# A change to a kernel

A Trainium2 kernel in Tile. Each change is traced through the code before it is run; then its result is given, and at the end why.

## The inputs

From the reference program:

~~~python
D_MODEL = 1024
BATCH = 1
SEQ = 512
DEPTH = 2
HEAD_DIM = 64
MIX_WIDTH = D_MODEL
FOX_HEADS = MIX_WIDTH // (4 * HEAD_DIM)
MOBA_HEADS = MIX_WIDTH // (4 * HEAD_DIM)
RWKV_HEADS = MIX_WIDTH // (2 * HEAD_DIM)
FOX_WIDTH = FOX_HEADS * HEAD_DIM
MOBA_WIDTH = MOBA_HEADS * HEAD_DIM
RWKV_WIDTH = RWKV_HEADS * HEAD_DIM
RWKV_DECAY_LORA = 64
RWKV_ICLR_LORA = 64
RWKV_GATE_LORA = 160
RWKV_GN_EPS = 64e-5
FOX_IN = 3 * FOX_WIDTH + FOX_HEADS
MOBA_IN = 3 * MOBA_WIDTH
RWKV_IN = 3 * RWKV_WIDTH + RWKV_DECAY_LORA + RWKV_ICLR_LORA + RWKV_GATE_LORA
IN_WIDTH = FOX_IN + MOBA_IN + RWKV_IN
FOX_QBLOCK = 128
MOBA_BLOCK = 256
MOBA_TOPK = 3
MOBA_QCHUNK = 32
ROPE_THETA = 500000.0
ROPE_DIM = HEAD_DIM // 4
FFN_DIM = 2816
MEM_LEN = 256
XATTN_HEADS = 4
XATTN_HEAD_DIM = 128
XATTN_WIDTH = XATTN_HEADS * XATTN_HEAD_DIM
NORM_EPS = 1e-6
kernel_name = 'hybrid_fox_rwkv7_moba_macaron'
~~~

The reference program's inputs, by name, type and shape:

~~~text
x: float32 [1, 512, 1024]
mem: float32 [1, 256, 1024]
positions: int32 [1, 512]
ffn1_norm: float32 [2, 1024]
ffn1_w_in: float32 [2, 1024, 5632]
ffn1_w_out: float32 [2, 2816, 1024]
mix_norm: float32 [2, 1024]
mix_w_in: float32 [2, 1024, 3364]
mix_w_out: float32 [2, 1024, 1024]
fox_f_bias: float32 [2, 4]
fox_q_gain: float32 [2, 64]
fox_k_gain: float32 [2, 64]
moba_q_gain: float32 [2, 64]
moba_k_gain: float32 [2, 64]
rwkv_mu: float32 [2, 1824]
rwkv_w0: float32 [2, 512]
rwkv_w2: float32 [2, 64, 512]
rwkv_a0: float32 [2, 512]
rwkv_a2: float32 [2, 64, 512]
rwkv_g2: float32 [2, 160, 512]
rwkv_k_k: float32 [2, 512]
rwkv_k_a: float32 [2, 512]
rwkv_r_k: float32 [2, 8, 64]
rwkv_ln_w: float32 [2, 512]
rwkv_ln_b: float32 [2, 512]
xattn_norm: float32 [2, 1024]
xattn_mem_norm: float32 [2, 1024]
xattn_w_q: float32 [2, 1024, 512]
xattn_w_kv: float32 [2, 1024, 1024]
xattn_q_gain: float32 [2, 128]
xattn_k_gain: float32 [2, 128]
xattn_w_out: float32 [2, 512, 1024]
ffn2_norm: float32 [2, 1024]
ffn2_w_in: float32 [2, 1024, 5632]
ffn2_w_out: float32 [2, 2816, 1024]
~~~

## The kernel

This version passes the check below. Parts that the changes do not touch are left out, as marked.

~~~python
import numpy as np
import concourse.bass as bass
from concourse import mybir
from concourse.masks import make_identity
F32 = mybir.dt.float32
F32R = mybir.dt.float32r
BF16 = mybir.dt.bfloat16
I32 = mybir.dt.int32
AF = mybir.ActivationFunctionType
ALU = mybir.AluOpType
AX = mybir.AxisListType
PSUM = bass.MemoryType.PSUM
P = 128
D = 1024
KC = D // P
# ... lines 16 to 21 stand in the diff
Z_LO = Z_R + 3 * 512
DECAY = float(np.exp(-0.5))
GN_EPS = 64e-5
# ... lines 25 to 39 left out
H = (slice(0, 64), slice(64, 128))
def c3(ap):
    return ap.rearrange("p (c t) -> p c t", c=8)
def f32(ap):
    return ap.bitcast(F32)
class TagPool:
    def __init__(self, pool, bufs):
        self.pool, self.bufs = pool, bufs
    def tile(self, shape, dtype, name, tag):
        return self.pool.tile(shape, dtype, name=name, tag=tag, bufs=self.bufs.get(tag, 1))
class Trunk:
    def __init__(self, tc, ins, out):
        self.tc, self.nc, self.ins, self.out = tc, tc.nc, ins, out
    def load_raw(self, src, kc, cols, dst=None, off=0):
# ... lines 54 to 58 left out
    def split(self, v, gain=None):
        nc = self.nc
        a, n = v.shape[1], v.shape[2]
        hi = self.wpool.tile([P, 1024], F32R, name="whi", tag="whi")
        lo = self.wpool.tile([P, 1024], F32R, name="wlo", tag="wlo")
# ... lines 64 to 69 left out
        mm = self.nc.tensor.matmul
        mm(ps, lh, rh, start=start, stop=False)
        mm(ps, lh, rl, start=False, stop=False)
        mm(ps, ll, rh, start=False, stop=stop)
    def setup(self, const):
        nc, ins = self.nc, self.ins
        self.ident = const.tile([P, P], F32, name="ident")
# ... lines 77 to 90 left out
    def load_params(self, pool, pspool):
        nc, ins = self.nc, self.ins
        n = self.nparam
        for l in range(DEPTH):
            st = pool.tile([P, P], F32, name="pstage", tag="pstage")
            nc.gpsimd.memset(st, 1.0)
            for name, o in self.poff.items():
                ap = ins[name][l]
                if len(ap.shape) == 2:
                    ap = ap.rearrange("a b -> (a b)")
                w = ap.shape[0]
                full = w // P
                if full:
# ... lines 104 to 109 stand in the diff
    def par(self, name, l, i=0):
        o = self.poff[name] + i
        return self.params[:, l, o:o + 1]
    def load_x(self, pool, pspool):
        nc = self.nc
        xin = self.ins['x'][0]
        toks = []
        for t in range(NT):
            xt = pool.tile([P, D], F32, name="xtok", tag="xtok")
# ... lines 119 to 123 left out
        ps = pspool.tile([P, 512], F32, name="psx", tag="st")
# ... lines 125 to 127 left out
    def norm_begin(self, name, l, pool):
        self.nrm = (name, l, pool)
        self.xh = self.xg.tile([P, KC, S], F32R, name="xh", tag="xh")
        self.xl = self.xg.tile([P, KC, S], F32R, name="xl", tag="xl")
        self.sqacc = pool.tile([P, S], F32, name="sqacc", tag="sqacc")
    def norm_chunk(self, m, pspool):
        nc = self.nc
        name, l, pool = self.nrm
        g = self.par(name, l, m)
        xm = self.x[:, m, :]
        nc.scalar.activation(self.xh[:, m, :], xm, AF.Copy, scale=g)
        nc.vector.scalar_tensor_tensor(self.xl[:, m, :], xm, g, f32(self.xh[:, m, :]), op0=ALU.mult, op1=ALU.subtract)
        if m == 0:
            nc.scalar.activation(self.sqacc, xm, AF.Square)
            return
        sq = pool.tile([P, S], F32, name="sq", tag="sq")
        nc.scalar.activation(sq, xm, AF.Square)
        if m < KC - 1:
            nc.gpsimd.tensor_tensor(self.sqacc, self.sqacc, sq, op=ALU.add)
            return
        ps = pspool.tile([P, 512], F32, name="psx", tag="st")
        for t in range(NT):
            c = slice(t * P, (t + 1) * P)
            nc.tensor.matmul(ps[:, t:t + 1], self.sqacc[:, c], self.ones[:, :1], start=True, stop=False)
            nc.tensor.matmul(ps[:, t:t + 1], sq[:, c], self.ones[:, :1], start=False, stop=True)
        ms = self.small.tile([P, NT], F32, name="ms", tag="ms")
        nc.vector.tensor_scalar(ms, ps[:, :NT], 1.0 / D, EPS, op0=ALU.mult, op1=ALU.add)
        self.rs = self.small.tile([P, NT], F32, name="rs", tag="rs")
        self.rsqrt(self.rs, ms)
        psb = pspool.tile([P, 512], F32, name="psx", tag="st")
        for t in range(NT):
            nc.tensor.transpose(psb[:, t * P:(t + 1) * P], self.rs[:, t:t + 1].to_broadcast([P, P]), self.ident)
        self.rsb = self.small.tile([P, S], F32, name="rsb", tag="rsb")
        nc.scalar.activation(self.rsb, psb, AF.Copy)
    def rsqrt(self, out, in_):
        self.nc.gpsimd.tensor_tensor(out, in_, self.mhalf.to_broadcast(list(in_.shape)), op=ALU.pow)
    def project_out(self, pspool, chunks, w, coef, after=None):
        nc = self.nc
        kc = w.shape[0] // P
        for u in range(4):
            raw = self.load_raw(w[:, u * 256:(u + 1) * 256], kc, 256)
            for j in range(2):
                m = 2 * u + j
                wh, wl = self.split(raw[:, :, j * P:(j + 1) * P])
                ps = pspool.tile([P, 512], F32, name="acc", tag="acc")
                for i, (k, h, lo) in enumerate(chunks):
                    self.three(ps, wh[:, k, :], wl[:, k, :], h, lo, i == 0, i == kc - 1)
                xm = self.x[:, m, :]
                nc.vector.scalar_tensor_tensor(xm, ps, coef, xm, op0=ALU.mult, op1=ALU.add)
                if after is not None:
                    after(m)
    def ffn(self, ap, sp, hpool, l, which, nxt):
        nc = self.nc
        w_in, w_out = self.ins[which + '_w_in'][l], self.ins[which + '_w_out'][l]
        xh, xl, rsb = self.xh, self.xl, self.rsb
        after = None
        for first, nu in ((0, 4), (4, 4), (8, 3)):
            chunks = []
            for u in range(first, first + nu):
                raws = [self.load_raw(w_in[:, o + u * 256:o + (u + 1) * 256], KC, 256) for o in (0, FF)]
                for j in range(2):
# ... lines 189 to 191 left out
                        ps = ap.tile([P, 512], F32, name="acc", tag="acc")
# ... lines 193 to 205 left out
                    chunks.append((len(chunks), th, tl))
            if first == 8:
                if nxt is None:
                    def after(m):
                        self.store_chunk(sp, hpool, m)
                else:
# ... lines 212 to 217 stand in the diff
        ps = pspool.tile([P, 512], F32, name="psx", tag="st")
        for t in range(NT):
            nc.tensor.transpose(ps[:, t * P:(t + 1) * P], self.x[:, m, t * P:(t + 1) * P], self.ident)
        o = pool.tile([P, S], F32, name="o", tag="g")
# ... lines 222 to 224 left out
    def make_masks(self, const, tmp):
# ... lines 226 to 242 left out
        t1 = tmp.tile([P, 64], F32, name="lmask1", tag="lmask1", bufs=1)
# ... lines 244 to 261 left out
        self.identb = const.tile([P, P], BF16, name="identb")
        nc.vector.tensor_copy(self.identb, self.ident)
        self.maskb = const.tile([P, P], BF16, name="maskb")
# ... lines 265 to 273 left out
        for sc in self.scP:
            self.nc.gpsimd.dma_start(sc.rearrange("h c s t -> (h c s t)").rearrange("(p n) -> p n", p=P), z)
    def derive_params(self, const):
        nc = self.nc
        d = self.dpar = const.tile([P, DEPTH, 13], F32, name="dpar")
        for l in range(DEPTH):
            for o, name in ((0, 'rwkv_w0'), (4, 'rwkv_a0')):
                nc.vector.tensor_scalar(d[:, l, o:o + 4], self.params[:, l, self.poff[name]:self.poff[name] + 4], 0.5, None,
# ... lines 282 to 289 stand in the diff
        nc.scalar.dma_start(pi, self.ins['positions'][0].rearrange("(t p) -> t p", p=P))
        pf = pool.tile([NT, P], F32, name="posf", tag="posf")
        nc.vector.tensor_copy(pf, pi)
        ps = pspool.tile([P, 512], F32, name="psx", tag="st")
        nc.tensor.transpose(ps[:, :NT], pf, self.ident[:NT, :NT])
        pos = pool.tile([P, NT], F32, name="pos", tag="pos")
# ... lines 296 to 303 left out
        src = ang
        for c in PI_PARTS:
            nc.vector.scalar_tensor_tensor(r[:, 0], k, -c, src, op0=ALU.mult, op1=ALU.add)
            src = r[:, 0]
        nc.vector.tensor_scalar(r[:, 1], r[:, 0], TWO_PI / 4, None, op0=ALU.add)
# ... lines 309 to 316 stand in the diff
            self.three(ps[:m], wh[:, k, :], wl[:, k, :], self.xh[:, k, :], self.xl[:, k, :], k == 0, k == KC - 1)
        return ps
    def shift(self, ps, m, mu, out):
        nc = self.nc
        z = self.rw.tile([P, S + 1], F32, name="zt", tag="zt")
        nc.gpsimd.memset(z[:m, 0:1], 0.0)
# ... lines 323 to 329 stand in the diff
        rawb = self.wpool.tile([P, KC * 256], F32, name="wraw", tag="wraw")[:, :KC * 36].rearrange("p (k n) -> p k n", k=KC)
        nc.sync.dma_start(rawb[:, :, 0:32], w[:, Z_LO + 256:Z_LO + 288].rearrange("(k p) n -> p k n", p=P))
        nc.sync.dma_start(rawb[:, :, 32:36], w[:, 768:772].rearrange("(k p) n -> p k n", p=P))
        self.tw = rw.tile([P, S], F32, name="tw", tag="tw")
        ps = self.zproj(ap, *self.split(raw[:, :, 0:P]), P)
        self.shift(ps, P, self.par('rwkv_mu', l, 12), self.tw)
        nc.scalar.activation(self.tw[0:64], self.tw[0:64], AF.Tanh)
        self.gs = []
        for i, m in ((0, P), (1, 32)):
            g = rw.tile([P, S], F32, name=f"gs{i}", tag=f"gs{i}")
            if i == 0:
# ... lines 341 to 352 stand in the diff
            nc.scalar.dma_start(fb[32:36, :], self.ins['fox_f_bias'][l].unsqueeze(1))
# ... lines 354 to 360 stand in the diff
        nc.vector.tensor_copy(f, pf[:, :16])
        e = rw.tile([P, 16], F32, name="fe", tag="fe")
        nc.vector.scalar_tensor_tensor(e, f, -1.0, f, op0=ALU.mult, op1=ALU.min)
        nc.scalar.activation(e, e, AF.Exp)
        q = rw.tile([P, 16], F32, name="fq", tag="fq")
# ... lines 366 to 368 left out
        t2 = rw.tile([P, 16], F32, name="ft", tag="ft")
        nc.vector.tensor_tensor(t2, e, e, op=ALU.mult)
        nc.vector.tensor_scalar(q, t2, 1.0 / 15, None, op0=ALU.mult)
        for d in (13, 11, 9, 7, 5, 3):
            nc.vector.scalar_tensor_tensor(q, q, 1.0 / d, t2, op0=ALU.add, op1=ALU.mult)
# ... lines 374 to 390 stand in the diff
        for i, nm in ((1, "k"), (0, "r"), (2, "v")):
            raw = self.load_raw(w[:, Z_R + i * 512 + hp * P:Z_R + i * 512 + hp * P + P], KC, P)
            pz = self.zproj(ap, *self.split(raw), P)
            out = rw.tile([P, S], F32, name="z" + nm, tag="z" + nm)
            self.shift(pz, P, self.par('rwkv_mu', l, 4 * i + hp), out)
            krv.append(out)
        return krv
    def rwkv_scaled(self, l, hp, krv, rp):
        nc, rw = self.nc, self.rw
        mm, tr = nc.tensor.matmul, nc.tensor.transpose
        ch = slice(hp * P, hp * P + P)
        k, r, v = krv
        st = {"v": v}
        def ps():
            return rp.tile([P, 512], F32, name="el", tag="el")
# ... lines 406 to 411 left out
        sq = e()
        nc.scalar.activation(sq, k, AF.Square, scale=kkg)
# ... lines 414 to 422 left out
        nc.scalar.activation(ld, pw, AF.Tanh, scale=0.5, bias=self.dpar[:, l, hp:hp + 1])
# ... lines 424 to 430 left out
        nc.scalar.activation(Di, L, AF.Exp, scale=-1.0)
        DC = st["DC"] = rw.tile([P, 8, 1], F32, name="DC", tag="DC")
# ... lines 433 to 436 left out
        nc.scalar.activation(a, pa, AF.Tanh, scale=0.5, bias=self.dpar[:, l, 4 + hp:5 + hp])
# ... lines 438 to 450 left out
        E = st["E"] = rw.tile([P, 8, 2, 64], F32, name="E", tag="E")
        B = st["B"] = rw.tile([P, 8, 2, 64], F32, name="B", tag="B")
# ... lines 453 to 458 left out
        R = st["R"] = rw.tile([P, 8, 64], F32, name="R", tag="R")
# ... lines 460 to 462 left out
        mm(pbn, self.blk, r, start=True, stop=True)
        nc.vector.tensor_tensor(v, v, pbn, op=ALU.mult)
        return st
    def rwkv_inverse(self, l, hp, st, rp):
        nc, rw = self.nc, self.rw
        mm, tr = nc.tensor.matmul, nc.tensor.transpose
        E, B, R, DC = st["E"], st["B"], st["R"], st["DC"]
        def ps(c=8):
            return rp.tile([P, 512], F32, name="t1", tag="t1").rearrange("p (c t) -> p c t", c=c)
# ... lines 472 to 477 left out
        scA, scP = self.scA[hp % 2], self.scP[hp % 2]
        for h in range(2):
            nc.sync.dma_start(scA[h].rearrange("c s t -> s c t"), G[H[h], h])
        A = rw.tile([64, 16, 16], F32, name="A16", tag="A16")
        for q in range(4):
# ... lines 483 to 489 stand in the diff
            nc.vector.tensor_tensor(tmp[:, 0:u, 0:n], A[:, 0:u, u:u + 1].to_broadcast([64, u, n]),
                                    I[:, u:u + 1, u:16].to_broadcast([64, u, n]), op=ALU.mult)
            nc.vector.tensor_tensor(I[:, 0:u, u:16], I[:, 0:u, u:16], tmp[:, 0:u, 0:n], op=ALU.subtract)
        for q in range(4):
            d = slice(16 * q, 16 * q + 16)
            nc.sync.dma_start(scP.rearrange("h c s t -> (h c) s t")[:, d, d], I[d])
        Pf = st["Pf"] = rw.tile([P, 8, 64], F32, name="Pf", tag="Pf")
# ... lines 497 to 499 left out
        N = st["N"] = rw.tile([P, 2, 8, 64], F32, name="N", tag="N")
# ... lines 501 to 506 left out
        nc.gpsimd.tensor_tensor(B2, B2, DC.to_broadcast([P, 8, P]), op=ALU.mult)
        BT = st["BT"] = rw.tile([P, 8, P], F32, name="BT", tag="BT")
        self.rwkv_rows(BT, B, ps)
        KV = st["KV"] = rw.tile([P, 8, P], F32, name="KV", tag="KV")
# ... lines 511 to 516 left out
        X = st["X"] = rw.tile([P, 8, 64], F32, name="X", tag="X")
        nc.scalar.activation(X, px, AF.Copy)
        def tk():
            return rw.tile([P, 8, 64], F32, name="tk1", tag="tk1")
# ... lines 521 to 547 left out
        nc.vector.tensor_tensor(Pf, Pf, p2, op=ALU.subtract)
        p4 = ps(16)
        V2 = rw.tile([P, 8, 32], F32, name="V2", tag="V2")
# ... lines 551 to 567 left out
    def rwkv_states(self, l, hp, st, rp):
        nc, rw = self.nc, self.rw
        mm, tr = nc.tensor.matmul, nc.tensor.transpose
        R, DC, N, BT, KV, X, Pf, bv = (st[n] for n in ("R", "DC", "N", "BT", "KV", "X", "Pf", "v"))
# ... lines 572 to 575 left out
        def ps(c=8):
            return rp.tile([P, 512], F32, name="t2", tag="t2").rearrange("p (c t) -> p c t", c=c)
        def tk():
            return rw.tile([P, 8, 64], F32, name="tk2", tag="tk2")
# ... lines 580 to 592 left out
        nc.gpsimd.tensor_tensor(Ac, self.id64.unsqueeze(1).to_broadcast([P, 8, 64]), DC.to_broadcast([P, 8, 64]), op=ALU.mult)
# ... lines 594 to 614 left out
        sm = rw.tile([P, 2, 2, NT], F32, name="sm", tag="sm")
# ... lines 616 to 628 left out
        nc.vector.tensor_reduce(var, y2, axis=AX.X, op=ALU.add)
        nc.vector.tensor_scalar(var, var, 1.0 / 64, GN_EPS, op0=ALU.mult, op1=ALU.add)
        self.rsqrt(var, var)
        nc.vector.tensor_tensor(yc, yc, var.unsqueeze(2).to_broadcast([P, 8, 64]), op=ALU.mult)
# ... lines 633 to 639 stand in the diff
        mm(pgt, g2[:, 0, :], self.gs[0], start=True, stop=False)
        mm(pgt, g2[0:32, 1, :], self.gs[1][0:32], start=False, stop=True)
        nc.vector.tensor_tensor(out, out, pgt, op=ALU.mult)
    def ztok(self, w, col, us, ap, sink):
        for u in us:
            raw = self.load_raw(w[:, col + u * 256:col + (u + 1) * 256], KC, 256)
            parts = [self.split(raw[:, 4 * i:4 * i + 4, :]) for i in range(2)]
            pss = [ap.tile([P, 512], F32, name="acc", tag="acc") for _ in range(2)]
            for t in range(NT):
                o = pss[t // 2][:, (t % 2) * 256:(t % 2) * 256 + 256]
                for i, (wh, wl) in enumerate(parts):
                    for kk in range(4):
                        k = 4 * i + kk
                        a, b = self.xh[:, k, t * P:(t + 1) * P], self.xl[:, k, t * P:(t + 1) * P]
                        mm = self.nc.tensor.matmul
                        mm(o, a, wh[:, kk, :], start=k == 0, stop=False)
                        mm(o, b, wh[:, kk, :], start=False, stop=False)
# ... lines 657 to 689 stand in the diff
        nc.vector.tensor_reduce(mx, sp[:, :, :n], axis=AX.X, op=ALU.max)
        nc.vector.tensor_scalar(mx, mx, -scale, None, op0=ALU.mult)
        p = at.tile([P, 2, S], F32, name="p", tag="p")
        sm = at.tile([P, 2], F32, name="sm", tag="sm")
        for h in range(2):
# ... lines 695 to 755 stand in the diff
        self.rsqrt(ms, ms)
        for k in range(0, KC, 2):
            ps = bp.tile([P, 512], F32, name="acc", tag="acc")
# ... lines 759 to 761 left out
            for i in range(2):
                g = self.par('xattn_mem_norm', l, k + i)
                src = ps[:, i * 256:(i + 1) * 256]
# ... lines 765 to 767 left out
        kt = mt[:, :, 0:512]
        for u in range(4):
            raw = self.load_raw(w[:, u * 256:(u + 1) * 256], KC, 256)
            ps = bp.tile([P, 512], F32, name="acc", tag="acc")
            parts = [self.split(raw[:, 4 * i:4 * i + 4, :]) for i in range(2)]
            for t in range(2):
                for i, (wh, wl) in enumerate(parts):
                    for kk in range(4):
                        k = 4 * i + kk
                        self.three(ps[:, t * 256:(t + 1) * 256], mh[:, k, t * P:(t + 1) * P], ml[:, k, t * P:(t + 1) * P],
                                   wh[:, kk, :], wl[:, kk, :], k == 0, k == KC - 1)
            dst = kt if u < 2 else self.mv
            for t in range(2):
# ... lines 781 to 822 stand in the diff
        def sb(name, bufs=1):
# ... lines 824 to 893 stand in the diff
                                         self.ins['xattn_w_out'][l], 1.0, lambda m: self.norm_chunk(m, sp))
# ... lines 895 to 904 stand in the diff
                self.load_params(ld, ldp)
                self.make_masks(const, ld)
                self.make_scratch(ld)
                self.derive_params(const)
                self.rope_tables(const, ld, ldp)
# ... lines 910 to 913 left out
            for l in range(DEPTH):
                for which in ('ffn1', 'ffn2'):
# ... lines 916 to 918 left out
                    with tc.tile_pool(name="h", bufs=1, reuse_waits="tile") as hp_, \
                            tc.tile_pool(name="fp", bufs=6, space=PSUM, reuse_waits="tile") as fp, \
                            tc.tile_pool(name="fps", bufs=2, space=PSUM, reuse_waits="tile") as fps:
# ... lines 922 to 927 left out
    arrays, ins = {}, {}
# ... lines 929 to 931 left out
        ins[name] = nc.dram_tensor(f"in_{name}_dram", a.shape, mybir.dt.from_np(a.dtype), kind="ExternalInput").ap()
# ... lines 933 to 937 left out
~~~

## The check

Each version is built for the chip and then run in the instruction-level simulator with its race detector on. The run must end, and the outputs must be finite and agree with the reference within bounds. A version can fail by a data race, a semaphore race, a deadlock, NaN or inf, wrong values, a read of memory that it has not written, or a refusal by the build. The simulator fills memory that was never written with NaN and refuses most reads of bytes that still belong to an earlier tile. Tile gives a tile its slot at its first write; tiles of one tag take their slots in the order in which the code first writes them, while other ready work may be reordered; a deadlock over slots is found when the kernel is built.

## Change 1, to the kernel above

~~~diff
--- before.py
+++ after.py
@@ -16,6 +16,8 @@
 S = 512
 NT = S // P
 DEPTH = 2
+RW = {"e": 3, "tk1": 2, "tk2": 3, "zv": 2, "Pf": 2, "DC": 2}
+RP = {"acc": 2, "el": 1, "t1": 1, "t2": 2, "sp": 1}
 FF = 2816
 EPS = 1e-6
 Z_R = 772 + 768
@@ -104,6 +106,8 @@
                     nc.scalar.dma_start(st[o:o + full, :], ap[:full * P].rearrange("(r p) -> r p", p=P))
                 if w % P:
                     nc.scalar.dma_start(st[o + full:o + full + 1, :w % P], ap[full * P:].unsqueeze(0))
+                if w == 64:
+                    nc.scalar.dma_start(st[o:o + 1, 64:], ap.unsqueeze(0))
             ps = pspool.tile([P, 512], F32, name="psx", tag="st")
             nc.tensor.transpose(ps[:, :n], st[:n, :], self.ident[:n, :n])
             nc.vector.tensor_copy(self.params[:, l, :], ps[:, :n])
@@ -212,6 +216,8 @@
                     self.norm_begin(*nxt, hpool)
                     def after(m):
                         self.norm_chunk(m, sp)
+                        if which == 'ffn1':
+                            nc.sync.dma_start(self.scx[m], self.x[:, m, :])
             self.project_out(ap, chunks, w_out[first * 256:(first + nu) * 256, :], 0.5, after)
     def store_chunk(self, pspool, pool, m):
         nc = self.nc
@@ -282,8 +288,7 @@
                                         op0=ALU.mult)
             o = self.poff['rwkv_k_a']
             nc.vector.tensor_scalar(d[:, l, 8:12], self.params[:, l, o:o + 4], -1.0, 1.0, op0=ALU.mult, op1=ALU.add)
-            nc.vector.tensor_copy(d[:, l, 12:13], self.par('fox_q_gain', l))
-            nc.vector.tensor_scalar(d[0:64, l, 12:13], self.par('fox_q_gain', l)[0:64], 0.125, None, op0=ALU.mult)
+            nc.vector.tensor_scalar(d[:, l, 12:13], self.par('fox_q_gain', l), 0.125, None, op0=ALU.mult)
     def rope_tables(self, const, pool, pspool):
         nc = self.nc
         pi = pool.tile([NT, P], I32, name="posi", tag="posi")
@@ -309,8 +314,13 @@
         nc.vector.tensor_scalar(k, r[:, 1], TWO_PI / 2, None, op0=ALU.is_gt)
         nc.vector.scalar_tensor_tensor(r[:, 1], k, -TWO_PI, r[:, 1], op0=ALU.mult, op1=ALU.add)
         nc.vector.tensor_scalar(r, r, SAFE_PI, -SAFE_PI, op0=ALU.min, op1=ALU.max)
-        self.sc = const.tile([P, 2, NT, 8], F32, name="sc")
-        nc.scalar.activation(self.sc, r, AF.Sin)
+        sc = pool.tile([P, 2, NT, 8], F32, name="sc", tag="sc")
+        nc.scalar.activation(sc, r, AF.Sin)
+        self.sc = const.tile([P, 2, NT, 16], F32, name="sc16")
+        for i in range(2):
+            c = slice(8 * i, 8 * i + 8)
+            nc.vector.tensor_copy(self.sc[:, 0, :, c], sc[:, 1])
+            nc.vector.tensor_scalar(self.sc[:, 1, :, c], sc[:, 0], 2.0 * i - 1, None, op0=ALU.mult)
     def zproj(self, pspool, wh, wl, m):
         ps = pspool.tile([P, 512], F32, name="acc", tag="acc")
         for k in range(KC):
@@ -323,7 +333,7 @@
         nc.vector.tensor_tensor(z[:m, 1:], ps[:m], self.rsb[:m], op=ALU.mult)
         nc.gpsimd.tensor_tensor(out, z[:m, 0:S], z[:m, 1:], op=ALU.subtract)
         nc.vector.scalar_tensor_tensor(out, out, mu, z[:m, 1:], op0=ALU.mult, op1=ALU.add)
-    def rwkv_prep(self, l, ap):
+    def rwkv_prep(self, l, ap, rp, at, ab):
         nc, rw = self.nc, self.rw
         w = self.ins['mix_w_in'][l]
         raw = self.load_raw(w[:, Z_LO:Z_LO + 256], KC, 256)
@@ -341,12 +351,12 @@
                 ps = self.zproj(ap, *self.split(raw[:, :, P:2 * P]), P)
             else:
                 ps = self.zproj(ap, *self.split(rawb), 36)
-                self.fox_gates(l, ps, ap)
+                self.fox_gates(l, ps, rp, at, ab)
             self.shift(ps, m, self.par('rwkv_mu', l, 13 + i)[:m], g[:m])
             nc.scalar.activation(g[:m], g[:m], AF.Tanh, scale=0.5)
             nc.vector.tensor_scalar(g[:m], g[:m], 0.5, 0.5, op0=ALU.mult, op1=ALU.add)
             self.gs.append(g)
-    def fox_gates(self, l, ps, ap):
+    def fox_gates(self, l, ps, rp, at, ab):
         nc, rw = self.nc, self.rw
         fb = rw.tile([P, 1], F32, name="fb", tag="fb")
         with nc.allow_non_contiguous_dma(reason="four biases"):
@@ -354,7 +364,7 @@
         fz = rw.tile([P, S], F32, name="fz", tag="e")
         nc.vector.tensor_tensor(fz[32:36], ps[32:36], self.rsb[32:36], op=ALU.mult)
         nc.vector.tensor_scalar(fz[32:36], fz[32:36], fb[32:36], None, op0=ALU.add)
-        pf = ap.tile([P, 512], F32, name="acc", tag="acc")
+        pf = rp.tile([P, 512], F32, name="t1", tag="t1")
         for t in range(NT):
             nc.tensor.transpose(pf[:, t * 4:t * 4 + 4], fz[32:36, t * P:(t + 1) * P], self.ident[32:36, 32:36])
         f = rw.tile([P, 16], F32, name="f", tag="f")
@@ -374,17 +384,29 @@
         nc.vector.scalar_tensor_tensor(q, q, 1.0, e, op0=ALU.add, op1=ALU.mult)
         nc.vector.tensor_scalar(f, f, 0.0, None, op0=ALU.min)
         nc.vector.scalar_tensor_tensor(f, q, -2.0, f, op0=ALU.mult, op1=ALU.add)
-        pc = ap.tile([P, 512], F32, name="acc", tag="acc")
+        pc = rp.tile([P, 512], F32, name="t1", tag="t1")
         for t in range(NT):
             for u in range(t + 1):
                 nc.tensor.matmul(pc[:, t * 4:t * 4 + 4], self.upper if u == t else self.ones, f[:, u * 4:u * 4 + 4],
                                  start=u == 0, stop=u == t)
-        c = pc[:, :16].rearrange("p (t h) -> p t h", t=NT)
-        qk = self.fqk
-        nc.vector.tensor_copy(qk[:, :, 0:4, 64], c)
-        nc.gpsimd.memset(qk[:, :, 0:4, 65:66], 1.0)
-        nc.gpsimd.memset(qk[:, :, 4:8, 64:65], 1.0)
-        nc.vector.tensor_scalar(qk[:, :, 4:8, 65], c, -1.0, None, op0=ALU.mult)
+        cp = rw.tile([P, 3, 16], BF16, name="cp", tag="cp")
+        nc.vector.tensor_copy(f, pc[:, :16])
+        for i in range(3):
+            nc.vector.tensor_copy(cp[:, i], f)
+            if i < 2:
+                nc.vector.tensor_tensor(f, f, cp[:, i], op=ALU.subtract)
+        src = cp.rearrange("p i (t a h) -> p i t a h", t=NT, a=2)
+        for dst, o, sg in ((self.cq, 0, 1.0), (self.ck, 3, -1.0)):
+            pd = ab.tile([P, 2, 512], F32, name="sp", tag="sp")
+            for a in range(2):
+                tb = at.tile([P, NT, P], F32, name="p", tag="p" if a == 0 else "pT")
+                nc.gpsimd.memset(tb, 1.0)
+                for i in range(3):
+                    nc.vector.tensor_scalar(tb.rearrange("p t (h c) -> p t h c", h=2)[:, :, :, o + i], src[:, i, :, a, :], sg, None,
+                                            op0=ALU.mult)
+                for t in range(NT):
+                    nc.tensor.transpose(pd[:, a, t * P:(t + 1) * P], tb[:, t], self.ident)
+            nc.vector.tensor_copy(dst, pd)
     def rwkv_z(self, l, hp, ap):
         w, rw = self.ins['mix_w_in'][l], self.rw
         krv = []
@@ -483,7 +505,7 @@
             d = slice(16 * q, 16 * q + 16)
             nc.sync.dma_start(A[d], scA.rearrange("h c s t -> (h c) s t")[:, d, d])
         I = rw.tile([64, 16, 16], F32, name="P16", tag="P16")
-        tmp = rw.tile([64, 16, 16], F32, name="T16", tag="T16")
+        tmp = rw.tile([64, 16, 16], F32, name="T16", tag="V2")
         nc.vector.tensor_copy(I, self.id16[0:64])
         for u in range(15, 0, -1):
             n = 16 - u
@@ -633,7 +655,7 @@
         pyt = ps(1)[:, 0, :]
         for t in range(NT):
             tr(pyt[:, t * P:(t + 1) * P], yc[:, 2 * t:2 * t + 2, :].rearrange("p a b -> p (a b)"), self.ident)
-        out = self.yr[:, hp, :]
+        out = self.yr[:, 2 + hp, :]
         nc.scalar.activation(out, pyt, AF.Identity, scale=self.par('rwkv_ln_w', l, hp), bias=self.par('rwkv_ln_b', l, hp))
         nc.gpsimd.tensor_tensor(out, out, bv, op=ALU.add)
         pgt = ps(1)[:, 0, :]
@@ -657,33 +679,52 @@
                         mm(o, a, wl[:, kk, :], start=False, stop=k == KC - 1)
             for t in range(NT):
                 sink(t, pss[t // 2][:, (t % 2) * 256:(t % 2) * 256 + 256], u * 256, (u + 1) * 256)
-    def qkv(self, l, col, us, ap, qk, vt):
-        nc = self.nc
+    def values(self, l, col, ap, vt):
         def sink(t, ps, lo, hi):
-            i = lo // 256
-            dst = vt[:, t, :] if i == 2 else qk[:, t, 4 * i:4 * i + 4, 0:64]
-            nc.scalar.activation(dst, ps if i == 2 else ps.rearrange("p (h d) -> p h d", h=4), AF.Copy,
-                                 scale=self.rs[:, t:t + 1])
-        self.ztok(self.ins['mix_w_in'][l], col, us, ap, sink)
-    def head_rms(self, at, q3, n, d):
-        nc = self.nc
-        sq = at.tile([P, 512], F32, name="hsq", tag="hsq")
-        sq3 = sq[:, :n * d].rearrange("p (n d) -> p n d", n=n)
+            self.nc.scalar.activation(vt[:, t, :], ps, AF.Copy, scale=self.rs[:, t:t + 1])
+        self.ztok(self.ins['mix_w_in'][l], col, (2,), ap, sink)
+    def heads(self, w, col, u, ap, at, ab, dst, d, gain, pre=None):
+        nc = self.nc
+        n = NT * 256 // d
+        q = at.tile([P, NT, 256], F32, name="p", tag="p")
+        def sink(t, ps, lo, hi):
+            nc.scalar.activation(q[:, t, :], ps, AF.Copy, scale=self.rs[:, t:t + 1])
+        self.ztok(w, col, (u,), ap, sink)
+        def finish():
+            sq = at.tile([P, NT, 256], F32, name="pT", tag="pT")
+            self.head_rms(at, q.rearrange("p t (h d) -> p (t h) d", d=d), sq.rearrange("p t (h d) -> p (t h) d", d=d), n, d)
+            if pre is not None:
+                pre(q, sq)
+            ps = ab.tile([P, 2, 512], F32, name="sp", tag="sp")
+            for a in range(2):
+                for t in range(NT):
+                    nc.tensor.transpose(ps[:, a, t * P:(t + 1) * P], q[:, t, a * P:(a + 1) * P], self.ident)
+            if gain is None:
+                nc.vector.tensor_copy(dst, ps)
+            else:
+                nc.scalar.activation(dst, ps, AF.Copy, scale=gain)
+        return finish
+    def head_rms(self, at, q3, sq3, n, d):
+        nc = self.nc
         nc.gpsimd.tensor_tensor(sq3, q3, q3, op=ALU.mult)
-        r = at.tile([P, 8], F32, name="hr", tag="hr")
+        r = at.tile([P, 16], F32, name="hr", tag="hr")
         nc.vector.tensor_reduce(r[:, :n], sq3, axis=AX.X, op=ALU.add)
         nc.vector.tensor_scalar(r[:, :n], r[:, :n], 1.0 / d, EPS, op0=ALU.mult, op1=ALU.add)
         self.rsqrt(r[:, :n], r[:, :n])
         nc.vector.tensor_tensor(q3, q3, r[:, :n].unsqueeze(2).to_broadcast([P, n, d]), op=ALU.mult)
-    def rope(self, at, q, t):
-        nc = self.nc
-        x = q[:, :, 0:16].rearrange("p h (a b) -> p h a b", a=2)
-        cs = at.tile([P, 2, 8, 2, 8], F32, name="cs", tag="cs")
-        for i in range(2):
-            f = self.sc[:, 1 - i, t, :].unsqueeze(1).unsqueeze(1).to_broadcast([P, 8, 2, 8])
-            nc.vector.tensor_tensor(cs[:, i], x, f, op=ALU.mult)
-        nc.vector.tensor_tensor(x[:, :, 0, :], cs[:, 0, :, 0, :], cs[:, 1, :, 1, :], op=ALU.subtract)
-        nc.vector.tensor_tensor(x[:, :, 1, :], cs[:, 0, :, 1, :], cs[:, 1, :, 0, :], op=ALU.add)
+    def rope(self, l, i):
+        nc = self.nc
+        def pre(q, tmp):
+            nc.vector.tensor_tensor(q.rearrange("p t (h d) -> p (t h) d", d=64), q.rearrange("p t (h d) -> p (t h) d", d=64),
+                                    self.gm[:, i, :].unsqueeze(1).to_broadcast([P, 16, 64]), op=ALU.mult)
+            x = q.rearrange("p t (h d) -> p t h d", d=64)[:, :, :, 0:16]
+            m = tmp.rearrange("p t (i h d) -> p i t h d", i=4, d=16)
+            c, s = (self.sc[:, j].unsqueeze(2).to_broadcast([P, NT, 4, 16]) for j in range(2))
+            nc.vector.tensor_tensor(m[:, 0], x, c, op=ALU.mult)
+            nc.vector.tensor_tensor(m[:, 1, :, :, 0:8], x[:, :, :, 8:16], s[:, :, :, 0:8], op=ALU.mult)
+            nc.vector.tensor_tensor(m[:, 1, :, :, 8:16], x[:, :, :, 0:8], s[:, :, :, 8:16], op=ALU.mult)
+            nc.vector.tensor_tensor(x, m[:, 0], m[:, 1], op=ALU.add)
+        return pre
     def softmax_pt(self, at, bp, sp, n, scale=1.0):
         nc = self.nc
         mx = at.tile([P, 2], F32, name="mx", tag="mx")
@@ -695,61 +736,53 @@
             nc.scalar.activation(p[:, h, :n], sp[:, h, :n], AF.Exp, scale=scale, bias=mx[:, h:h + 1], accum_out=sm[:, h:h + 1])
         nc.vector.reciprocal(sm, sm)
         pT = at.tile([P, 2, S], F32, name="pT", tag="pT")
+        pt = bp.tile([P, 2, 512], F32, name="sp", tag="sp")
         for h in range(2):
             nc.vector.tensor_scalar(p[:, h, :n], p[:, h, :n], sm[:, h:h + 1], None, op0=ALU.mult)
-            pt = bp.tile([P, 512], F32, name="pt", tag="pt")
             for j in range(n // P):
-                nc.tensor.transpose(pt[:, j * P:(j + 1) * P], p[:, h, j * P:(j + 1) * P], self.ident)
+                nc.tensor.transpose(pt[:, h, j * P:(j + 1) * P], p[:, h, j * P:(j + 1) * P], self.ident)
             if h == 0:
-                nc.scalar.activation(pT[:, h, :n], pt[:, :n], AF.Copy)
+                nc.scalar.activation(pT[:, h, :n], pt[:, h, :n], AF.Copy)
             else:
-                nc.vector.tensor_copy(pT[:, h, :n], pt[:, :n])
+                nc.vector.tensor_copy(pT[:, h, :n], pt[:, h, :n])
         return pT.rearrange("p h (j q) -> p h j q", q=P)
-    def causal(self, l, at, bp, qk, vt, d, y0, prep):
+    def causal(self, at, bp, qT, kT, vt, t, pr, out, fox):
         nc = self.nc
         mm = nc.tensor.matmul
-        kT = at.tile([P, 4, S], F32, name="kT", tag="kT")
-        for t in range(NT):
-            self.head_rms(at, qk[:, t, :, 0:64], 8, 64)
-            gq, gk = prep(t)
-            qT = at.tile([P, 4, P], F32, name="qT", tag="qT")
-            for i in range(2):
-                ps = bp.tile([P, 512], F32, name="acc", tag="acc")
-                for h in range(4):
-                    nc.tensor.transpose(ps[0:d, h * P:(h + 1) * P], qk[:, t, 4 * i + h, :], self.ident)
-                src = ps[0:d].rearrange("p (h q) -> p h q", h=4)
-                if i == 0:
-                    nc.scalar.activation(qT[0:d], src, AF.Copy, scale=gq)
-                elif gk is None:
-                    nc.vector.tensor_copy(kT[0:d, :, t * P:(t + 1) * P], src)
-                else:
-                    nc.vector.tensor_scalar(kT[0:d, :, t * P:(t + 1) * P], src, gk, None, op0=ALU.mult)
-            n = (t + 1) * P
-            po = bp.tile([P, 512], F32, name="po", tag="po")
-            for pr in range(2):
-                sp = bp.tile([P, 2, 512], F32, name="sp", tag="sp")
-                for h in range(2):
-                    mm(sp[:, h, :n], qT[0:d, 2 * pr + h, :], kT[0:d, 2 * pr + h, :n], start=True, stop=False)
-                    mm(sp[:, h, t * P:n], self.identb, self.maskb, start=False, stop=True)
-                pT = self.softmax_pt(at, bp, sp, n)
-                for h in range(2):
-                    for j in range(t + 1):
-                        mm(po[64 * h:64 * h + 64, pr * P:(pr + 1) * P], vt[:, j, (2 * pr + h) * 64:(2 * pr + h + 1) * 64],
-                           pT[:, h, j, :], start=j == 0, stop=j == t)
-            src = po[:, :2 * P].rearrange("p (a q) -> p a q", a=2)
-            yh, yl = self.yh[:, y0:y0 + 2, t * P:(t + 1) * P], self.yl[:, y0:y0 + 2, t * P:(t + 1) * P]
-            nc.scalar.activation(yh, src, AF.Copy)
-            nc.vector.tensor_tensor(yl, src, f32(yh), op=ALU.subtract)
+        n = (t + 1) * P
+        tq = slice(t * P, n)
+        sp = bp.tile([P, 2, 512], F32, name="sp", tag="sp")
+        for h in range(2):
+            mm(sp[:, h, :n], qT[H[h], pr, tq], kT[H[h], pr, :n], start=True, stop=False)
+        if fox:
+            for h in range(2):
+                r = slice(64 * h, 64 * h + 6)
+                mm(sp[:, h, :n], self.cq[r, pr, tq], self.ck[r, pr, :n], start=False, stop=False)
+        for h in range(2):
+            mm(sp[:, h, tq], self.identb, self.maskb, start=False, stop=True)
+        pT = self.softmax_pt(at, bp, sp, n)
+        po = bp.tile([P, 2, 512], F32, name="sp", tag="sp")[:, 0] if bp.bufs.get("po") is None else \
+            bp.tile([P, 512], F32, name="po", tag="po")
+        for h in range(2):
+            c = slice((2 * pr + h) * 64, (2 * pr + h + 1) * 64)
+            for j in range(t + 1):
+                mm(po[H[h], :P], vt[:, j, c], pT[:, h, j, :], start=j == 0, stop=j == t)
+        out(po[:, :P])
+    def split_y(self, src, k, c):
+        nc = self.nc
+        nc.scalar.activation(self.yh[:, k, c], src, AF.Copy)
+        nc.vector.tensor_tensor(self.yl[:, k, c], src, f32(self.yh[:, k, c]), op=ALU.subtract)
     def mem_kv(self, l, kv, at, bp):
         nc = self.nc
         self.mkT = kv.tile([P, 4, 256], F32, name="mkT", tag="mkT")
         self.mv = kv.tile([P, 2, 512], F32, name="mv", tag="mv")
-        mt = at.tile([P, 2, D], F32, name="mt", tag="mt")
-        mh = at.tile([P, KC, 256], F32R, name="mh", tag="mh")
-        ml = at.tile([P, KC, 256], F32R, name="ml", tag="ml")
+        mhl = self.xg.tile([P, 2, KC, 256], F32R, name="mhl", tag="xh")
+        mh, ml = mhl[:, 0], mhl[:, 1]
+        mtk = self.xg.tile([P, 2, 2, D], F32, name="mtk", tag="xl")
+        mt = mtk[:, 0]
         ms = at.tile([P, 2], F32, name="mms", tag="mms")
         nc.scalar.dma_start(mt, self.ins['mem'][0].rearrange("(t p) d -> p t d", p=P))
-        sq = mh.rearrange("p k n -> p (k n)")[:, :D]
+        sq = mtk[:, 1, 0]
         for t in range(2):
             nc.scalar.activation(sq, mt[:, t, :], AF.Square, accum_out=ms[:, t:t + 1])
         nc.vector.tensor_scalar(ms, ms, 1.0 / D, EPS, op0=ALU.mult, op1=ALU.add)
@@ -781,42 +814,39 @@
                 nc.scalar.activation(dst[:, t, (u % 2) * 256:(u % 2) * 256 + 256], ps[:, t * 256:(t + 1) * 256], AF.Copy,
                                      scale=ms[:, t:t + 1])
         for t in range(2):
-            self.head_rms(at, kt[:, t, :].rearrange("p (h d) -> p h d", h=4), 4, P)
+            self.head_rms(at, kt[:, t, :].rearrange("p (h d) -> p h d", h=4),
+                          mtk[:, 1, 1, t * 512:(t + 1) * 512].rearrange("p (h d) -> p h d", h=4), 4, P)
             ps = bp.tile([P, 512], F32, name="acc", tag="acc")
             for h in range(4):
                 nc.tensor.transpose(ps[:, h * P:(h + 1) * P], kt[:, t, h * P:(h + 1) * P], self.ident)
             nc.vector.tensor_scalar(self.mkT[:, :, t * P:(t + 1) * P], ps.rearrange("p (h k) -> p h k", h=4),
                                     self.par('xattn_k_gain', l), None, op0=ALU.mult)
-    def xattn(self, l, xp, ap, bp):
+    def xattn(self, l, xp, bp):
         nc = self.nc
         mm = nc.tensor.matmul
-        q = xp.tile([P, NT, 512], F32, name="xq", tag="xq")
-        def sink(t, ps, lo, hi):
-            nc.scalar.activation(q[:, t, lo:hi], ps, AF.Copy, scale=self.rs[:, t:t + 1])
-        self.ztok(self.ins['xattn_w_q'][l], 0, range(2), ap, sink)
         oh = xp.tile([P, 4, S], F32R, name="oh", tag="oh")
         ol = xp.tile([P, 4, S], F32R, name="ol", tag="ol")
-        for t in range(NT):
-            self.head_rms(xp, q[:, t, :].rearrange("p (h d) -> p h d", h=4), 4, P)
-            ps = bp.tile([P, 512], F32, name="pt", tag="pt")
-            for h in range(4):
-                nc.tensor.transpose(ps[:, h * P:(h + 1) * P], q[:, t, h * P:(h + 1) * P], self.ident)
-            qT = xp.tile([P, 512], F32, name="xqT", tag="xqT")
-            nc.scalar.activation(qT, ps, AF.Copy, scale=self.par('xattn_q_gain', l))
-            po = bp.tile([P, 512], F32, name="po", tag="po")
-            for pr in range(2):
+        qTs, fin = [], []
+        for u in range(2):
+            qTs.append(xp.tile([P, 2, S], F32, name="xqT", tag="xqT"))
+            fin.append(self.heads(self.ins['xattn_w_q'][l], 0, u, bp, xp, bp, qTs[u], P, self.par('xattn_q_gain', l)))
+        for u in range(2):
+            fin[u]()
+            for t in range(NT):
+                tq = slice(t * P, (t + 1) * P)
                 sp = bp.tile([P, 2, 512], F32, name="sp", tag="sp")
                 for i in range(2):
-                    h = 2 * pr + i
-                    mm(sp[:, i, :256], qT[:, h * P:(h + 1) * P], self.mkT[:, h, :], start=True, stop=True)
+                    mm(sp[:, i, :256], qTs[u][:, i, tq], self.mkT[:, 2 * u + i, :], start=True, stop=True)
                 pT = self.softmax_pt(xp, bp, sp, 256, scale=P ** -0.5)
+                po = bp.tile([P, 512], F32, name="po", tag="po")
                 for i in range(2):
-                    h = 2 * pr + i
+                    h = 2 * u + i
                     for j in range(2):
-                        mm(po[:, h * P:(h + 1) * P], self.mv[:, j, h * P:(h + 1) * P], pT[:, i, j, :], start=j == 0, stop=j == 1)
-            src = po.rearrange("p (h q) -> p h q", h=4)
-            nc.scalar.activation(oh[:, :, t * P:(t + 1) * P], src, AF.Copy)
-            nc.vector.tensor_tensor(ol[:, :, t * P:(t + 1) * P], src, f32(oh[:, :, t * P:(t + 1) * P]), op=ALU.subtract)
+                        mm(po[:, i * P:(i + 1) * P], self.mv[:, j, h * P:(h + 1) * P], pT[:, i, j, :], start=j == 0, stop=j == 1)
+                src = po[:, :256].rearrange("p (h q) -> p h q", h=2)
+                o = oh[:, 2 * u:2 * u + 2, tq]
+                nc.scalar.activation(o, src, AF.Copy)
+                nc.vector.tensor_tensor(ol[:, 2 * u:2 * u + 2, tq], src, f32(o), op=ALU.subtract)
         return oh, ol
     def mixer_and_xattn(self, l):
         tc, nc = self.tc, self.nc
@@ -824,70 +854,96 @@
             return tc.tile_pool(name=name, bufs=bufs, reuse_waits="tile")
         def pp(name, bufs=1):
             return tc.tile_pool(name=name, bufs=bufs, space=PSUM, reuse_waits="tile")
+        xt = self.xp.tile([P, KC, S], F32, name="qkT", tag="x")
+        fq, fk, mq, mk = (xt[:, 2 * i:2 * i + 2, :] for i in range(4))
         with sb("raw") as raw:
-            self.fqk = raw.tile([P, NT, 8, 66], F32, name="fqk", tag="fqk")
-            mqk = raw.tile([P, NT, 8, 64], F32, name="mqk", tag="mqk")
             fv = raw.tile([P, NT, 256], F32, name="fv", tag="fv")
             mv = raw.tile([P, NT, 256], F32, name="mvv", tag="mvv")
-            self.yr = raw.tile([P, 4, S], F32, name="yr", tag="yr")
-            with sb("rw") as rw_, pp("zp", 2) as ap, pp("rp", 1) as rp_:
-                rp = TagPool(rp_, {"el": 1, "t1": 2, "t2": 3})
-                self.rw = TagPool(rw_, {"e": 3, "tk1": 2, "tk2": 4, "zv": 2, "Pf": 2, "DC": 2})
-                self.rwkv_prep(l, ap)
-                fox = lambda *us: self.qkv(l, 0, us, ap, self.fqk, fv)
-                moba = lambda *us: self.qkv(l, 772, us, ap, mqk, mv)
+            self.yr = raw.tile([P, 6, S], F32, name="yr", tag="yr")
+            self.cq = raw.tile([P, 2, S], BF16, name="cq", tag="cq")
+            self.ck = raw.tile([P, 2, S], BF16, name="ck", tag="ck")
+            self.gm = raw.tile([P, 2, 64], F32, name="gm", tag="gm")
+            for i, nm in enumerate(('moba_q_gain', 'moba_k_gain')):
+                nc.scalar.dma_start(self.gm[:, i, :], self.ins[nm][l].unsqueeze(0).to_broadcast([P, 64]))
+            nc.vector.tensor_scalar(self.gm[:, 0, :], self.gm[:, 0, :], 0.125, None, op0=ALU.mult)
+            with sb("rw") as rw_, pp("rp", 1) as rp_:
+                rp = TagPool(rp_, RP)
+                self.rw = at = TagPool(rw_, RW)
+                w = self.ins['mix_w_in'][l]
                 st, inv = {}, {}
-                def scaled(hp):
-                    st[hp] = self.rwkv_scaled(l, hp, self.rwkv_z(l, hp, ap), rp)
+                def scaled(hp, z=None):
+                    st[hp] = self.rwkv_scaled(l, hp, z or self.rwkv_z(l, hp, rp), rp)
                     inv[hp] = self.rwkv_inverse(l, hp, st[hp], rp)
                     next(inv[hp])
                 def rest(hp):
                     for _ in inv[hp]:
                         pass
-                fill = [lambda: fox(0, 1), lambda: (fox(2), moba(0)), lambda: moba(1, 2)]
-                scaled(0)
+                def fox(t, pr):
+                    self.causal(at, rp, fq, fk, fv, t, pr,
+                                lambda ps: nc.scalar.activation(self.yr[:, pr, t * P:(t + 1) * P], ps, AF.Copy), True)
+                z0 = self.rwkv_z(l, 0, rp)
+                self.rwkv_prep(l, rp, rp, at, rp)
+                scaled(0, z0)
+                f0 = self.heads(w, 0, 0, rp, at, rp, fq, 64, self.dpar[:, l, 12:13])
                 rest(0)
-                for hp in range(4):
-                    if hp < 3:
-                        scaled(hp + 1)
-                    self.rwkv_states(l, hp, st[hp], rp)
-                    if hp < 3:
-                        fill[hp]()
-                        rest(hp + 1)
+                f0()
+                scaled(1)
+                f0 = self.heads(w, 0, 1, rp, at, rp, fk, 64, self.par('fox_k_gain', l))
+                self.rwkv_states(l, 0, st[0], rp)
+                f0()
+                self.values(l, 0, rp, fv)
+                rest(1)
+                scaled(2)
+                fox(0, 0)
+                self.rwkv_states(l, 1, st[1], rp)
+                fox(0, 1)
+                fox(1, 0)
+                f0 = self.heads(w, 772, 0, rp, at, rp, mq, 64, None, self.rope(l, 0))
+                rest(2)
+                f0()
+                scaled(3)
+                fox(1, 1)
+                fox(2, 0)
+                self.rwkv_states(l, 2, st[2], rp)
+                f0 = self.heads(w, 772, 1, rp, at, rp, mk, 64, None, self.rope(l, 1))
+                rest(3)
+                f0()
+                self.values(l, 772, rp, mv)
+                fox(2, 1)
+                self.rwkv_states(l, 3, st[3], rp)
+                fox(3, 0)
+                fox(3, 1)
             with sb("kv") as kv:
-                with sb("yy") as yy:
+                yy_ = sb("yy")
+                yy = yy_.__enter__()
+                with pp("bp") as bp_:
                     self.yh = yy.tile([P, KC, S], F32R, name="yh", tag="yh")
                     self.yl = yy.tile([P, KC, S], F32R, name="yl", tag="yl")
-                    with tc.tile_pool(name="bp", bufs=1, space=PSUM, reuse_waits="tile") as bp_:
-                        bp = TagPool(bp_, {"acc": 2, "pt": 1, "po": 1, "sp": 2})
-                        with sb("at") as at:
-                            gm = at.tile([P, 2, 64], F32, name="gm", tag="gm")
-                            for i, nm in enumerate(('moba_q_gain', 'moba_k_gain')):
-                                nc.scalar.dma_start(gm[:, i, :], self.ins[nm][l].unsqueeze(0).to_broadcast([P, 64]))
-                            nc.vector.tensor_scalar(gm[:, 0, :], gm[:, 0, :], 0.125, None, op0=ALU.mult)
-                            self.causal(l, at, bp, self.fqk, fv, 66, 0,
-                                        lambda t: (self.dpar[0:66, l, 12:13], self.par('fox_k_gain', l)[0:66]))
-                            for j in range(4):
-                                nc.scalar.activation(self.yh[:, 2 + j, :], self.yr[:, j, :], AF.Copy)
-                                nc.gpsimd.tensor_tensor(self.yl[:, 2 + j, :], self.yr[:, j, :], f32(self.yh[:, 2 + j, :]), op=ALU.subtract)
-                            def prep(t):
-                                for i in range(2):
-                                    v = mqk[:, t, 4 * i:4 * i + 4, :]
-                                    nc.vector.tensor_tensor(v, v, gm[:, i, :].unsqueeze(1).to_broadcast([P, 4, 64]), op=ALU.mult)
-                                self.rope(at, mqk[:, t], t)
-                                return 1.0, None
-                            self.causal(l, at, bp, mqk, mv, 64, 6, prep)
-                        with sb("mem") as mp:
-                            self.mem_kv(l, kv, mp, bp)
-                    with sb("sq") as sqp, pp("wo", 4) as ap, pp("wos", 2) as sp:
-                        self.norm_begin('xattn_norm', l, sqp)
-                        self.project_out(ap, [(k, self.yh[:, k, :], self.yl[:, k, :]) for k in (2, 3, 4, 5, 0, 1, 6, 7)],
-                                         self.ins['mix_w_out'][l], 1.0, lambda m: self.norm_chunk(m, sp))
-                with sb("xp") as xp:
-                    with pp("xa", 1) as xa_, pp("xb", 1) as xb_:
-                        xa = TagPool(xa_, {"acc": 2})
-                        xb = TagPool(xb_, {"pt": 1, "po": 1, "sp": 2})
-                        oh, ol = self.xattn(l, xp, xa, xb)
+                    bp = TagPool(bp_, {"acc": 1, "po": 1, "sp": 3})
+                    with sb("at") as at_:
+                        at = TagPool(at_, {"p": 2, "pT": 2, "mx": 2, "sm": 2, "hr": 2})
+                        def step(t, pr):
+                            self.causal(at, bp, mq, mk, mv, t, pr,
+                                        lambda ps: self.split_y(ps, 6 + pr, slice(t * P, (t + 1) * P)), False)
+                        for k in range(6):
+                            nc.scalar.activation(self.yh[:, k, :], self.yr[:, k, :], AF.Copy)
+                            nc.gpsimd.tensor_tensor(self.yl[:, k, :], self.yr[:, k, :], f32(self.yh[:, k, :]), op=ALU.subtract)
+                        for t in range(NT):
+                            for pr in range(2):
+                                step(t, pr)
+                        self.mem_kv(l, kv, at, bp)
+                with sb("sq") as sqp, pp("wo", 4) as ap, pp("wos", 2) as sp:
+                    self.x = self.xp.tile([P, KC, S], F32, name="x", tag="x")
+                    for m in range(KC):
+                        nc.sync.dma_start(self.x[:, m, :], self.scx[m])
+                    self.norm_begin('xattn_norm', l, sqp)
+                    self.project_out(ap, [(k, self.yh[:, k, :], self.yl[:, k, :]) for k in (2, 3, 4, 5, 0, 1, 6, 7)],
+                                     self.ins['mix_w_out'][l], 1.0, lambda m: self.norm_chunk(m, sp))
+                yy_.__exit__(None, None, None)
+                with sb("xa") as xa_:
+                    xp = TagPool(xa_, {"p": 3, "pT": 2, "mx": 2, "sm": 2, "hr": 2, "xqT": 2})
+                    with pp("xb", 1) as xb_:
+                        oh, ol = self.xattn(l, xp, TagPool(xb_, {"acc": 2, "po": 2, "sp": 2}))
                     with sb("sq") as sqp, pp("wo", 4) as ap, pp("wos", 2) as sp:
                         self.norm_begin('ffn2_norm', l, sqp)
                         self.project_out(ap, [(k, oh[:, k, :], ol[:, k, :]) for k in range(4)],
@@ -895,10 +951,12 @@
     def run(self):
         tc, nc = self.tc, self.nc
         with tc.tile_pool(name="const", bufs=1) as const, tc.tile_pool(name="xg", bufs=1) as self.xg, \
+                tc.tile_pool(name="xs", bufs=1) as self.xp, \
                 tc.tile_pool(name="small", bufs=1) as self.small, tc.tile_pool(name="w", bufs=1) as wp:
             self.wpool = TagPool(wp, {"wraw": 2, "whi": 3, "wlo": 3})
             self.setup(const)
-            self.x = const.tile([P, KC, S], F32, name="x")
+            self.x = self.xp.tile([P, KC, S], F32, name="x", tag="x")
+            self.scx = self.tc.dram_tile([KC, P, S], F32, name="scx")
             with tc.tile_pool(name="ld", bufs=4, reuse_waits="tile") as ld, \
                     tc.tile_pool(name="ldp", bufs=2, space=PSUM, reuse_waits="tile") as ldp:
                 toks = self.load_x(ld, ldp)
~~~

### Trace

1. Inventory, in diff order.
 - `RW`, `RP`: pool counts; t1 2→1, t2 3→2, tk2 4→3, new PSUM tag `sp` 1, `acc` 2.
 - `load_params`: copies a 64-wide gain into columns 64: of its row.
 - `ffn`: stores x chunks to DRAM `scx` after ffn1.
 - `derive_params`, `rope_tables`: 0.125 on all 128 rows; table `sc16` [P,2,4,16].
 - `rwkv_prep`, `fox_gates`: scratch moves to t1; gates become bf16 tiles `cq`, `ck`.
 - `T16` takes tag V2; `yr` row becomes 2+hp.
 - `values`, `heads`, `head_rms`, `rope`: batched over four token tiles.
 - `softmax_pt`, `causal`, `split_y`: one (t, pr) step; tags `sp`, `p`, `pT`.
 - `mem_kv`: `mhl` on tag xh, `mtk` on tag xl. `xattn`: two head pairs.
 - `mixer_and_xattn`, `run`: `qkT` shares tag "x" with self.x; x reloaded from `scx`.

2. PSUM banks. rp: acc 2 + el 1 + t1 1 + t2 2 + sp 1×2 = 8. bp: acc 1 + po 1 + sp 3×2 = 8. xb: acc 2 + po 2 + sp 2×2 = 8. The Trainium skill gives 8 banks of 2 KiB per partition; each pool fits exactly.

3. Single slot `sp` in rp. `causal` writes scores in `sp`, and `softmax_pt` reads them through the max and two Exp calls. Does `pt = bp.tile(... tag="sp")` wait on itself? Its first write is a transpose of `p`, after both Exps; scores have no later reader. `po` takes the same tag because `bp.bufs.get("po") is None` in RP, and its first matmul follows both copies of `pt` into `pT`. The next score tile follows `out`. The chain runs one way.

4. Single `p` and `pT` in the rw pool. `heads` holds `q` in `p` until `finish()`. Between each `f0 = self.heads(...)` and `f0()` stand only `rest(..)` or `rwkv_states(..)`; no `fox` call. `finish` takes pT after the previous pT user is done. In `fox_gates` the a=0 and a=1 builders use p and pT, and the second pass reuses them after its transposes. In xattn, p has 3 slots: q0 and q1 held, one left for the softmax, so that closes as well.

5. t1 with one slot. `fox_gates` copies `pf` into `f` before `pc` is written, and `pc` is read by `tensor_copy(f, pc[:, :16])`. In the inverse, several matmul blocks are left out; the printed `p2` is consumed by the subtract before `p4 = ps(16)`. In the states, `pyt` is read into `out` before `pgt` is written. Whether hidden blocks hold two t1, three t2 or four tk2 tiles cannot be read here; no printed line does.

6. V2 shared by `tmp`. Both take 1024 bytes per partition (16·16·4 and 8·32·4). `tmp` ends with the u=1 trip; V2 is made later in the same generator, and `rest(hp)` exhausts one generator before the next starts. No cycle.

7. Gate algebra. cp has 16 columns as (t, a, h), 4·2·2. For a=1, tb column h·64+o+i receives part i of head 2+h. cq: rows 0..2 hold c parts, 3..5 ones; ck: rows 0..2 ones, 3..5 −c parts. Product over six rows is Σc_q − Σc_k, the former 64/65 rows' term. The three bf16 parts carry about 24 bits, and `memset(tb, 1.0)` fills unused entries. Row 64h..64h+5 matches for both operands, so dim 0 starts at 0 and 64.

8. Accumulation in scores. First trip t=0: n=128; `start=True` on bank h, gate with start=False, mask with start=False. t=2: n=384, mask on 256:384. t=3: n=512, mask on 384:512. Each h has its own bank, so a start clears only its own bits. Does the six-row matmul run beside the 64-row one in the same bank? Both start in row group 0 (or 64) and overlap physically, and the Trainium skill says MATMULs complete in program order. `po[H[h], :P]` uses different quadrants, which start independently.

9. Head layout. `heads` for fox: n=4·256/64=16, hr [P,16] fits; channel a·128+64·h+d lands at partition 64h+d. The q gain needs rows 64:127 too, which the new load writes through `st[o:o+1, 64:]`, and `derive_params` scales all. Value columns (2·pr+h)·64 match; yr rows 0,1 fox, 2..5 rwkv, 6,7 from `split_y`: all eight covered.

10. Rope. Table 0 is cos twice; table 1 is −sin for i=0, +sin for i=1. m has 4·4·16=256 columns; x1·cos − x2·sin and x2·cos + x1·sin come out. `tmp` is the finished square tile; its reduce is tracked.

11. Tag "x". Old x is last read by norm_chunk and the eight `dma_start(self.scx[m], ...)`; `qkT` is first written in `f0()`, and moba reads it last. New x then loads all eight chunks before `project_out` adds. Could the reload meet an unfinished store? `dram_tile` goes through Tile's dependency tracking, and qkT's first write already waits on the store's read. After xattn the same x continues into ffn2.

12. Tags xh, xl. mhl is 2·8·256·4 = 16384 bytes, as is xh (8·512·4); mtk 2·2·1024·4 = 16384. `mem_kv` is after the last mixer projection; `norm_begin` takes new tiles later. `sq` at mtk[:,1,0] and the head_rms scratch at mtk[:,1,1,t·512:] do not overlap kt in mtk[:,0].

13. Space. raw falls from 33,024 to 25,088 bytes; rw gains p and pT (8192) plus small tiles, loses tk2 2048 and T16 1024. Net about −2.7 KB. x moved from const to xs at the same size.

14. Operands. GpSimd touches only SBUF tiles (memset tb, q·q, yr subtract); PSUM reads over two banks go to Vector or Scalar, and the Trainium skill says trn2 can read multiple PSUM banks in one instruction. yy is closed before xa opens, in stack order.

15. Weighing. Riskiest is the shared tag "x" with its DRAM round trip, closed by the tracked stores before `qkT` and by the eight reload DMAs before `project_out`. The reduced t1, t2 and tk2 counts leave a remaining possibility of a slot cycle in hidden lines; printed lines release each tile in order. The forecast is a pass.

Verdict before the run: it passes the check (chance of passing: 75 in 100).

### Result

The version passed the check.

## Why change 1 passed

A near version read memory that it had not written, or went out of bounds:

~~~text
RuntimeError: Attempt to read data for sbuf tensor yr_2673 (id: 325) accessed memory that's potentially conflicting with
  - th_2044 (line 51, 
~~~

From that version to this one:

~~~diff
--- before.py
+++ after.py
@@ -656,5 +656,5 @@
         for t in range(NT):
             tr(pyt[:, t * P:(t + 1) * P], yc[:, 2 * t:2 * t + 2, :].rearrange("p a b -> p (a b)"), self.ident)
-        out = self.yr[:, hp, :]
+        out = self.yr[:, 2 + hp, :]
         nc.scalar.activation(out, pyt, AF.Identity, scale=self.par('rwkv_ln_w', l, hp), bias=self.par('rwkv_ln_b', l, hp))
         nc.gpsimd.tensor_tensor(out, out, bv, op=ALU.add)
@@ -926,7 +926,7 @@
                             self.causal(at, bp, mq, mk, mv, t, pr,
                                         lambda ps: self.split_y(ps, 6 + pr, slice(t * P, (t + 1) * P)), False)
-                        for j, k in enumerate((0, 1, 2, 3, 4, 5)):
-                            nc.scalar.activation(self.yh[:, k, :], self.yr[:, j, :], AF.Copy)
-                            nc.gpsimd.tensor_tensor(self.yl[:, k, :], self.yr[:, j, :], f32(self.yh[:, k, :]), op=ALU.subtract)
+                        for k in range(6):
+                            nc.scalar.activation(self.yh[:, k, :], self.yr[:, k, :], AF.Copy)
+                            nc.gpsimd.tensor_tensor(self.yl[:, k, :], self.yr[:, k, :], f32(self.yh[:, k, :]), op=ALU.subtract)
                         for t in range(NT):
                             for pr in range(2):
~~~

The result could most easily have broken in the shared tile `yr`. It has six rows, `raw.tile([P, 6, S], F32, name="yr", tag="yr")`, and two writers. The fox callback writes `self.yr[:, pr, t * P:(t + 1) * P]`, which is rows 0 and 1. The RWKV states write `out = self.yr[:, 2 + hp, :]`, which is rows 2 to 5 for hp 0 to 3. The loop `for k in range(6)` that fills `yh` and `yl` reads all six, so each row read has one writer.

The near version has `out = self.yr[:, hp, :]`. RWKV then writes rows 0 to 3 and nothing writes rows 4 and 5. Its message is a read of `yr_2673` that meets memory of `th_2044`, by its name likely an earlier feed-forward tile. The message prints no row, but rows 4 and 5 are the only ones without a writer, so they are the likely ones. The two writers also collide on rows 0 and 1, where the fox output, traced later, replaces RWKV's values.

The deciding rule is that for most reads a tile's bytes must be written under its own name before they are read. It comes from the check's statement and the message.

On a chip. No chip run of this version is shown, and a pass in the simulator leaves that open.

The trace in hindsight. Step 9 decided it: "yr rows 0,1 fox, 2..5 rwkv, 6,7 from `split_y`" is the row account that the near version breaks. The last step named tag "x" as riskiest; the near version failed at `yr` instead. The rows 6 and 7 of step 9 are rows of `yh` and `yl`, since `yr` has six. The recounts hold: 8 banks in each of the three PSUM pools of step 2, 33,024 and 25,088 bytes in `raw`, 16,384 bytes for `mhl` and `mtk`. Step 5 rested on left-out lines for t1, t2 and tk2; the pass settles that the build found no slot deadlock with the smaller counts.

To carry over. When a change enlarges a shared tile and gives it a second writer, list the row index of every writer over its whole loop and compare the union with the rows that the reader loops over.
